# Extending the seven-product scheme in the FFN to hidden columns 4 to 7, with the matching order of weight units, output pieces and input sums

A Trainium2 kernel in Tile, reviewed for correctness before it was run.

## The reference

~~~python
import math
import jax, jax.numpy as jnp
from jax import lax
import numpy as np
D_MODEL = 1024
BATCH = 1
SEQ = 256
DEPTH = 2
N_MIXERS = 2
N_ATTN_LAYERS = (DEPTH + 1) // 2
N_SSM_LAYERS = DEPTH // 2
D_FF = 2816
ATTN_HEADS = 16
ATTN_HEAD_DIM = 64
KV_RANK = 256
IDX_HEADS = 8
IDX_HEAD_DIM = 64
TOPK_MAX = 256
Q_BLOCK = 128
ATTN_Q_DIM = ATTN_HEADS * ATTN_HEAD_DIM
ATTN_IN = ATTN_Q_DIM + KV_RANK + IDX_HEADS * IDX_HEAD_DIM + IDX_HEAD_DIM + IDX_HEADS
SSM_INNER = 2 * D_MODEL
SSM_HEAD_DIM = 64
SSM_HEADS = SSM_INNER // SSM_HEAD_DIM
SSM_GROUPS = 4
SSM_STATE = 128
SSM_CONV = 4
SSM_CHUNK = 128
SSM_CONV_DIM = SSM_INNER + 2 * SSM_GROUPS * SSM_STATE
SSM_IN = SSM_INNER + SSM_CONV_DIM + SSM_HEADS
DEEPNORM_ALPHA = (2.0 * DEPTH) ** 0.25
DEEPNORM_BETA = (8.0 * DEPTH) ** -0.25
LN_EPS = 1e-5
RMS_EPS = 1e-6
kernel_name = 'hybrid_dsa_ssd_macaron_deepnorm'
def layer_norm(x, g, b):
    xf = x.astype(jnp.float32)
    mu = jnp.mean(xf, -1, keepdims=True)
    var = jnp.mean(jnp.square(xf - mu), -1, keepdims=True)
    return ((xf - mu) * lax.rsqrt(var + LN_EPS) * g.astype(jnp.float32) + b.astype(jnp.float32)).astype(x.dtype)
def rms_norm(x, g):
    xf = x.astype(jnp.float32)
    ms = jnp.mean(jnp.square(xf), -1, keepdims=True)
    return (xf * lax.rsqrt(ms + RMS_EPS) * g.astype(jnp.float32)).astype(x.dtype)
def swiglu_ffn(x, w_in, w_out):
    gate, up = jnp.split(x @ w_in, 2, axis=-1)
    return (jax.nn.silu(gate) * up) @ w_out
def dsa_mixer(x, w_in, kv_norm_g, w_uk, w_uv, w_out):
    bsz, seq, _ = x.shape
    topk = min(TOPK_MAX, seq // 4)
    o1 = ATTN_Q_DIM
    o2 = o1 + KV_RANK
    o3 = o2 + IDX_HEADS * IDX_HEAD_DIM
    o4 = o3 + IDX_HEAD_DIM
    q, c_kv, q_idx, k_idx, w_idx = jnp.split(x @ w_in, [o1, o2, o3, o4], axis=-1)
    q = q.reshape(bsz, seq, ATTN_HEADS, ATTN_HEAD_DIM)
    c_kv = rms_norm(c_kv, kv_norm_g)
    q_idx = q_idx.reshape(bsz, seq, IDX_HEADS, IDX_HEAD_DIM)
    w_idx = w_idx * (IDX_HEADS ** -0.5)
    n_blk = seq // Q_BLOCK
    key_pos = jnp.arange(seq)
    def to_blocks(t):
        return jnp.moveaxis(t.reshape(bsz, n_blk, Q_BLOCK, *t.shape[2:]), 1, 0)
    def block(args):
        blk, q_b, qi_b, wi_b = args
        q_pos = blk * Q_BLOCK + jnp.arange(Q_BLOCK)
        s = jnp.einsum('bthd,bsd->bths', qi_b, k_idx).astype(jnp.float32) * (IDX_HEAD_DIM ** -0.5)
        score = jnp.einsum('bths,bth->bts', jax.nn.relu(s), wi_b.astype(jnp.float32))
        causal = key_pos[None, :] <= q_pos[:, None]
        score = jnp.where(causal[None], score, -jnp.inf)
        _, idx = lax.top_k(score, topk)
        valid = idx <= q_pos[None, :, None]
        c_sel = jax.vmap(lambda c, i: c[i])(c_kv, idx)
        q_abs = jnp.einsum('bthd,hdr->bthr', q_b, w_uk)
        logits = jnp.einsum('bthr,btkr->bthk', q_abs, c_sel).astype(jnp.float32) * (ATTN_HEAD_DIM ** -0.5)
        logits = jnp.where(valid[:, :, None, :], logits, -jnp.inf)
        p = jax.nn.softmax(logits, axis=-1).astype(c_sel.dtype)
        o_lat = jnp.einsum('bthk,btkr->bthr', p, c_sel)
        o = jnp.einsum('bthr,hrd->bthd', o_lat, w_uv)
        return o.reshape(bsz, Q_BLOCK, ATTN_Q_DIM)
    out = lax.map(block, (jnp.arange(n_blk), to_blocks(q), to_blocks(q_idx), to_blocks(w_idx)))
    out = jnp.moveaxis(out, 0, 1).reshape(bsz, seq, ATTN_Q_DIM)
    return out @ w_out
def ssd_scan(x, dt, a, b_in, c_in):
    bsz, seq, n_h, p_dim = x.shape
    nc = seq // SSM_CHUNK
    q_len = SSM_CHUNK
    g_n = SSM_GROUPS
    r_n = n_h // g_n
    xdt = (x.astype(jnp.float32) * dt[..., None]).reshape(bsz, nc, q_len, g_n, r_n, p_dim)
    a_dt = (dt * a).reshape(bsz, nc, q_len, g_n, r_n)
    a_cs_l = jnp.cumsum(a_dt, axis=2)
    a_cs = jnp.moveaxis(a_cs_l, 2, -1)
    bm = b_in.astype(jnp.float32).reshape(bsz, nc, q_len, g_n, SSM_STATE)
    cm = c_in.astype(jnp.float32).reshape(bsz, nc, q_len, g_n, SSM_STATE)
    seg = a_cs[..., :, None] - a_cs[..., None, :]
    tri = jnp.tril(jnp.ones((q_len, q_len), dtype=bool))
    decay = jnp.exp(jnp.where(tri, seg, -jnp.inf))
    cb = jnp.einsum('bclgn,bcsgn->bcgls', cm, bm)
    y_diag = jnp.einsum('bcgrls,bcsgrp->bclgrp', cb[:, :, :, None] * decay, xdt)
    decay_to_end = jnp.exp(a_cs_l[:, :, -1:] - a_cs_l)
    states = jnp.einsum('bclgn,bclgrp->bcgrpn', bm, xdt * decay_to_end[..., None])
    chunk_decay = jnp.exp(a_cs_l[:, :, -1])
    def step(h, inp):
        s_c, d_c = inp
        return h * d_c[..., None, None] + s_c, h
    h0 = jnp.zeros((bsz, g_n, r_n, p_dim, SSM_STATE), jnp.float32)
    _, prev = lax.scan(step, h0, (jnp.moveaxis(states, 1, 0), jnp.moveaxis(chunk_decay, 1, 0)))
    prev = jnp.moveaxis(prev, 0, 1)
    y_off = jnp.einsum('bclgn,bcgrpn->bclgrp', cm, prev) * jnp.exp(a_cs_l)[..., None]
    return (y_diag + y_off).reshape(bsz, seq, n_h, p_dim)
def ssd_mixer(x, w_in, conv_w, conv_b, dt_bias, a_log, d_skip, norm_g, w_out):
    bsz, seq, _ = x.shape
    z, xbc, dt = jnp.split(x @ w_in, [SSM_INNER, SSM_INNER + SSM_CONV_DIM], axis=-1)
    xbc_pad = jnp.pad(xbc, ((0, 0), (SSM_CONV - 1, 0), (0, 0)))
    conv = conv_b + xbc_pad[:, 0:seq] * conv_w[0]
    for k in range(1, SSM_CONV):
        conv = conv + xbc_pad[:, k:k + seq] * conv_w[k]
    xbc = jax.nn.silu(conv)
    xs, b_in, c_in = jnp.split(xbc, [SSM_INNER, SSM_INNER + SSM_GROUPS * SSM_STATE], axis=-1)
    xs = xs.reshape(bsz, seq, SSM_HEADS, SSM_HEAD_DIM)
    dt = jax.nn.softplus((dt + dt_bias).astype(jnp.float32))
    a = -jnp.exp(a_log.astype(jnp.float32))
    y = ssd_scan(xs, dt, a,
                 b_in.reshape(bsz, seq, SSM_GROUPS, SSM_STATE),
                 c_in.reshape(bsz, seq, SSM_GROUPS, SSM_STATE))
    y = y + xs.astype(jnp.float32) * d_skip.astype(jnp.float32)[:, None]
    yz = y.reshape(bsz, seq, SSM_INNER) * jax.nn.silu(z.astype(jnp.float32))
    yz = yz.reshape(bsz, seq, SSM_GROUPS, SSM_INNER // SSM_GROUPS)
    yz = yz * lax.rsqrt(jnp.mean(jnp.square(yz), -1, keepdims=True) + RMS_EPS)
    yz = (yz.reshape(bsz, seq, SSM_INNER) * norm_g.astype(jnp.float32)).astype(x.dtype)
    return yz @ w_out
def setup_inputs(seed: int = 0) -> dict:
    key = jax.random.key(seed)
    ks = jax.random.split(key, 20)
    f32 = jnp.float32
    D = D_MODEL
    nrm = lambda k, shape, s: jax.random.normal(k, shape, f32) * s
    x = jax.random.normal(ks[0], (BATCH, SEQ, D), f32)
    ln_g = 1.0 + nrm(ks[1], (DEPTH, 3, D), 0.02)
    ln_b = nrm(ks[2], (DEPTH, 3, D), 0.02)
    ffn1_w_in = nrm(ks[3], (DEPTH, D, 2 * D_FF), D ** -0.5)
    ffn1_w_out = nrm(ks[4], (DEPTH, D_FF, D), D_FF ** -0.5 * DEEPNORM_BETA)
    ffn2_w_in = nrm(ks[5], (DEPTH, D, 2 * D_FF), D ** -0.5)
    ffn2_w_out = nrm(ks[6], (DEPTH, D_FF, D), D_FF ** -0.5 * DEEPNORM_BETA)
    attn_w_in = nrm(ks[7], (N_ATTN_LAYERS, D, ATTN_IN), D ** -0.5)
    attn_kv_norm = 1.0 + nrm(ks[8], (N_ATTN_LAYERS, KV_RANK), 0.02)
    attn_w_uk = nrm(ks[9], (N_ATTN_LAYERS, ATTN_HEADS, ATTN_HEAD_DIM, KV_RANK), KV_RANK ** -0.5)
    attn_w_uv = nrm(ks[10], (N_ATTN_LAYERS, ATTN_HEADS, KV_RANK, ATTN_HEAD_DIM), KV_RANK ** -0.5)
    attn_w_out = nrm(ks[11], (N_ATTN_LAYERS, ATTN_Q_DIM, D), ATTN_Q_DIM ** -0.5 * DEEPNORM_BETA)
    ssm_w_in = nrm(ks[12], (N_SSM_LAYERS, D, SSM_IN), D ** -0.5)
    ssm_conv_w = nrm(ks[13], (N_SSM_LAYERS, SSM_CONV, SSM_CONV_DIM), SSM_CONV ** -0.5)
    ssm_conv_b = nrm(ks[14], (N_SSM_LAYERS, SSM_CONV_DIM), 0.01)
    dt0 = jnp.exp(jax.random.uniform(ks[15], (N_SSM_LAYERS, SSM_HEADS), f32,
                                     minval=math.log(1e-3), maxval=math.log(1e-1)))
    ssm_dt_bias = dt0 + jnp.log(-jnp.expm1(-dt0))
    ssm_a_log = jnp.log(jax.random.uniform(ks[16], (N_SSM_LAYERS, SSM_HEADS), f32, minval=1.0, maxval=16.0))
    ssm_d = 1.0 + nrm(ks[17], (N_SSM_LAYERS, SSM_HEADS), 0.02)
    ssm_norm_g = 1.0 + nrm(ks[18], (N_SSM_LAYERS, SSM_INNER), 0.02)
    ssm_w_out = nrm(ks[19], (N_SSM_LAYERS, SSM_INNER, D), SSM_INNER ** -0.5 * DEEPNORM_BETA)
    return {'x': x, 'ln_g': ln_g, 'ln_b': ln_b,
            'ffn1_w_in': ffn1_w_in, 'ffn1_w_out': ffn1_w_out,
            'ffn2_w_in': ffn2_w_in, 'ffn2_w_out': ffn2_w_out,
            'attn_w_in': attn_w_in, 'attn_kv_norm': attn_kv_norm,
            'attn_w_uk': attn_w_uk, 'attn_w_uv': attn_w_uv, 'attn_w_out': attn_w_out,
            'ssm_w_in': ssm_w_in, 'ssm_conv_w': ssm_conv_w, 'ssm_conv_b': ssm_conv_b,
            'ssm_dt_bias': ssm_dt_bias, 'ssm_a_log': ssm_a_log, 'ssm_d': ssm_d,
            'ssm_norm_g': ssm_norm_g, 'ssm_w_out': ssm_w_out}
def reference(x, ln_g, ln_b, ffn1_w_in, ffn1_w_out, ffn2_w_in, ffn2_w_out,
              attn_w_in, attn_kv_norm, attn_w_uk, attn_w_uv, attn_w_out,
              ssm_w_in, ssm_conv_w, ssm_conv_b, ssm_dt_bias, ssm_a_log, ssm_d,
              ssm_norm_g, ssm_w_out):
    for i in range(DEPTH):
        x = layer_norm(DEEPNORM_ALPHA * x + 0.5 * swiglu_ffn(x, ffn1_w_in[i], ffn1_w_out[i]), ln_g[i, 0], ln_b[i, 0])
        j = i // N_MIXERS
        if i % N_MIXERS == 0:
            m = dsa_mixer(x, attn_w_in[j], attn_kv_norm[j], attn_w_uk[j], attn_w_uv[j], attn_w_out[j])
        else:
            m = ssd_mixer(x, ssm_w_in[j], ssm_conv_w[j], ssm_conv_b[j], ssm_dt_bias[j],
                          ssm_a_log[j], ssm_d[j], ssm_norm_g[j], ssm_w_out[j])
        x = layer_norm(DEEPNORM_ALPHA * x + m, ln_g[i, 1], ln_b[i, 1])
        x = layer_norm(DEEPNORM_ALPHA * x + 0.5 * swiglu_ffn(x, ffn2_w_in[i], ffn2_w_out[i]), ln_g[i, 2], ln_b[i, 2])
    return x
_drawn_inputs = setup_inputs
def setup_inputs(seed=0):
    import zlib
    import numpy as np
    out = dict(_drawn_inputs(seed))
    spreads = {}
    factors = {'attn_kv_norm': 8.0, 'ssm_conv_b': 8.0, 'ssm_d': 8.0, 'ssm_norm_g': 8.0}
    for name, (base, spread) in spreads.items():
        noise = np.random.default_rng([zlib.crc32(name.encode()), seed]).standard_normal(out[name].shape)
        drawn = base * np.exp(spread * noise) if base else spread * noise
        out[name] = __import__('jax').numpy.asarray(drawn.astype(out[name].dtype))
    for name, factor in factors.items():
        out[name] = (out[name] * factor).astype(out[name].dtype)
    return out
~~~

## The kernel before

This version passed the check below.

Parts that the change does not touch are left out, as marked.

~~~python
from contextlib import ExitStack
import numpy as np
import concourse.bass as bass
import concourse.tile as tile
from concourse import mybir
from concourse._compat import with_exitstack
from concourse.masks import make_identity
F32 = mybir.dt.float32
F32R = mybir.dt.float32r
AF = mybir.ActivationFunctionType
ALU = mybir.AluOpType
AX = mybir.AxisListType
D = 1024
SEQ = 256
DEPTH = 2
DK = D // 128
FF = 2816
NJ = FF // 128
HEADS = 16
HD = 64
KVR = 256
IH = 8
TOPK = 64
INNER = 2048
SH = 32
SG = 4
ALPHA = (2.0 * DEPTH) ** 0.25
LN_EPS = 1e-5
RMS_EPS = 1e-6
MASKED = -1e30
TAKEN = -3e38
OQ, OC, OQI, OKI, OWI = 0, 1024, 1280, 1792, 1856
OZ, OXS, OB, OCC, ODT = 0, 2048, 4096, 4608, 5120
NA_ATTN = KVR + IH + HD
class Plan:
    def __init__(self):
        self.raws, self.forms = [], []
    def raw(self, a):
        self.raws.append(a)
        return len(self.raws) - 1
    def append(self, a):
        self.forms.append((self.raw(a), None, False))
        return self.forms[-1][0]
    def sum(self, r, other, dma=False):
        self.forms.append((r, other, dma))
WIDE = 2
LAG = 6
SEVEN = (8, 12, 16)
MOST = 2500
def ffn_steps():
    steps, j, o = [], 2 * WIDE, 0
    while j < NJ:
        kind, n = ('S', 4) if j in SEVEN else ('R', 1)
        j += n
        outs = list(range(o, min(o + 4, max(o, j - LAG))))
        o += len(outs)
        steps.append((kind, j - n, outs))
    assert o == NJ - LAG, o
    return steps
def ffn_units(ws, wi, wo, wide, lag, last=True):
    def colblk(c0):
        return wi[:, c0:c0 + 128]
    def ktile(blk):
        n = blk.shape[1]
        return blk.reshape(DK, 128, n).transpose(1, 0, 2)
    def out_unit(j):
        ws.append(wo[j * 128:(j + 1) * 128])
    for w in range(wide):
        j = 2 * w
        blk = np.concatenate([wi[:, j * 128:(j + 2) * 128], wi[:, FF + j * 128:FF + (j + 2) * 128]], axis=1)
        t = ktile(blk)
        for k in range(0, DK, 2):
            ws.append(t[:, k:k + 2].reshape(128, -1))
    def quarter(j, kh):
        blk = np.concatenate([wi[:, j * 128:(j + 2) * 128], wi[:, FF + j * 128:FF + (j + 2) * 128]], axis=1)
        t = ktile(blk)
        return [t[:, k:k + 2].reshape(128, -1) for k in (4 * kh, 4 * kh + 2)]
    for kind, j, outs in ffn_steps():
        if kind == 'S':
            outs = outs + [None] * (4 - len(outs))
            def out():
                o = outs.pop(0)
                if o is not None:
                    out_unit(o)
            b11 = [ws.append(a) for a in quarter(j, 0)]
            b12 = [ws.raw(a) for a in quarter(j + 2, 0)]
            for i in range(2):
                ws.sum(b11[i], b12[i])
            out()
            b22 = [ws.append(a) for a in quarter(j + 2, 1)]
            for i in range(2):
                ws.sum(b11[i], b22[i])
            out()
            for i in range(2):
                ws.sum(b12[i], b22[i], True)
            b21 = [ws.append(a) for a in quarter(j, 1)]
            out()
            for i in range(2):
                ws.sum(b11[i], b21[i], j < SEVEN[-1] or last)
            out()
        else:
            ws.append(ktile(colblk(j * 128)).reshape(128, -1))
            ws.append(ktile(colblk(FF + j * 128)).reshape(128, -1))
            for o in outs:
                out_unit(o)
    for j in range(NJ - lag, NJ):
        out_unit(j)
def a_units(ws, blk, per):
    t = blk.reshape(DK, 128, -1).transpose(1, 0, 2)
    for k in range(0, DK, per):
        n = min(per, DK - k)
        ws.append(t[:, k:k + n].reshape(128, -1))
def b_units(ws, wi, c0, n):
    for c in range(c0, c0 + n * 128, 128):
        ws.append(wi[:, c:c + 128].reshape(DK, 128, 128).transpose(1, 0, 2).reshape(128, -1))
def attn_units(ws, wi, uk, uv, wo):
    blk = np.concatenate([wi[:, OC:OC + KVR], wi[:, OWI:OWI + IH], wi[:, OKI:OKI + HD]], axis=1)
    a_units(ws, blk, 3)
    a_units(ws, wi[:, OQI:OQI + 512], 2)
    b_units(ws, wi, OQ, 4)
    ukt = uk.transpose(2, 0, 1).reshape(KVR, HEADS * HD)
    uvt = uv.transpose(1, 0, 2).reshape(KVR, HEADS * HD)
    for w in (ukt, uvt):
        for r in range(2):
            ws.append(w[r * 128:(r + 1) * 128])
    b_units(ws, wi, OQ + 512, 4)
    for k in range(8):
        ws.append(wo[k * 128:(k + 1) * 128])
def ssd_units(ws, wi, wo):
    def zcol(g):
        return wi[:, OZ + g * 512:OZ + (g + 1) * 512]
    def out(g, k0, k1):
        for k in range(4 * g + k0, 4 * g + k1):
            ws.append(wo[k * 128:(k + 1) * 128])
    def xs(g, i0, i1):
        b_units(ws, wi, OXS + g * 512 + i0 * 128, i1 - i0)
    blk = np.concatenate([wi[:, ODT:ODT + SH], zcol(0)], axis=1)
    a_units(ws, blk[:, :272], 3)
    a_units(ws, blk[:, 272:], 3)
    a_units(ws, zcol(1), 2)
    b_units(ws, wi, OB, 8)
    xs(0, 0, 4)
    for g in range(2):
        xs(g + 1, 0, 4)
        a_units(ws, zcol(g + 2), 2)
    for i in range(4):
        xs(3, i, i + 1)
        out(0, i, i + 1)
    for g in range(1, SG):
        out(g, 0, 4)
WARM = 3
FILL = 2
def all_units(v):
    ws = Plan()
    ffn_units(ws, v['ffn1_w_in'][0], v['ffn1_w_out'][0], WIDE, LAG)
    attn_units(ws, v['attn_w_in'][0], v['attn_w_uk'][0], v['attn_w_uv'][0], v['attn_w_out'][0])
    ffn_units(ws, v['ffn2_w_in'][0], v['ffn2_w_out'][0], WIDE, LAG, False)
    ffn_units(ws, v['ffn1_w_in'][1], v['ffn1_w_out'][1], WIDE, LAG, False)
    ssd_units(ws, v['ssm_w_in'][0], v['ssm_w_out'][0])
    ffn_units(ws, v['ffn2_w_in'][1], v['ffn2_w_out'][1], WIDE, LAG, False)
    return ws
class Weights:
    def __init__(self, nc, raw_tile, split_pool, src, widths, forms, slots, raws):
        self.nc, self.raw_tile, self.sp, self.src = nc, raw_tile, split_pool, src
        self.widths, self.forms, self.slots, self.raws = widths, forms, slots, raws
        self.offs = np.concatenate([[0], np.cumsum(np.array(widths) * 128)]).tolist()
        self.n, self.nraw = len(forms), len(widths)
        self.loaded = self.summed = self.made = self.done = self.dead = self.debt = 0
        self.defer = False
        self.scale = {}
        self.raw, self.hl, self.late = {}, {}, []
        self.uses = {}
        self.added, self.prior = set(), {}
        self.adds = [u for u, f in enumerate(forms) if f[2]]
        last = {}
        for u, f in enumerate(forms):
            self.prior[u] = last.get(f[0], (-1, None))
            last[f[0]] = (u, u)
            if f[1] is not None:
                last[f[1]] = (last.get(f[1], (-1, None))[0], u)
            for r in f[:2]:
                if r is not None:
                    self.uses[r] = self.uses.get(r, 0) + 1
    def parts(self, u):
        w = self.widths[self.forms[u][0]]
        return [(0, w // 2), (w // 2, w // 2)] if u == 0 else [(0, w)]
    def load(self):
        r = self.loaded
        w = self.widths[r]
        t = self.raw_tile("raw")
        for c, n in self.parts(0) if r == 0 else [(0, w)]:
            self.nc.sync.dma_start(t[:, c:c + n], bass.AP(tensor=self.src.tensor, offset=self.offs[r] + c,
                                                          ap=[[w, 128], [1, n]]))
        self.raw[r] = t
        self.loaded += 1
    def used(self, r):
        self.uses[r] -= 1
        if not self.uses[r]:
            self.raw.pop(r)
            self.dead += 1
    def owe(self, cols):
        self.debt += cols
# ... lines 203 to 217 left out
    def sum(self):
# ... lines 219 to 222 left out
        if other is not None and u not in self.added:
            held = [i for i, v in enumerate(self.late) if self.forms[v][0] == r]
            if held:
                self.lows(len(self.late) - 1 - held[-1])
            if dma:
                self.add(u)
# ... lines 229 to 232 left out
        self.summed += 1
    def sums(self, ahead=2):
        self.early()
        while self.summed < min(self.n, self.made + ahead):
# ... lines 237 to 242 left out
    def make(self, between=None):
# ... lines 244 to 249 left out
        h = self.sp.tile([128, 1024], F32R, name=f"wh{u}", tag="wh", bufs=self.slots)
        lo = self.sp.tile([128, 1024], F32R, name=f"wl{u}", tag="wl", bufs=self.slots)
# ... lines 252 to 267 left out
    def lows(self, keep=0):
        while len(self.late) > max(keep, 0):
            u = self.late.pop(0)
            h, lo = self.hl[u]
# ... lines 272 to 289 left out
    def pump(self, n=1, now=False, most=None):
# ... lines 291 to 300 left out
        else:
            self.sums()
    def get(self, u):
        while self.made <= u:
            assert self.made < self.done + self.slots, (u, self.done)
            self.make()
        if u in self.late:
            self.lows(len(self.late) - 1 - self.late.index(u))
        return self.hl[u]
    def retire(self, upto):
# ... lines 311 to 320 left out
def trunk_kernel(ctx: ExitStack, tc: tile.TileContext, widths, forms, x, ln_g, ln_b, wts, kvg, convp,
                 dt_bias, a_log, d_skip, norm_g, out):
    nc = tc.nc
    SLOTS, RAWS = 10, 4
    consts = ctx.enter_context(tc.tile_pool(name="consts", bufs=1))
    ring = ctx.enter_context(tc.tile_pool(name="ring", bufs=1))
    wk = ctx.enter_context(tc.tile_pool(name="wk", bufs=1))
    dram = ctx.enter_context(tc.tile_pool(name="dram", bufs=1, space=bass.MemoryType.DRAM))
    psum = ctx.enter_context(tc.tile_pool(name="psum", bufs=1, space=bass.MemoryType.PSUM))
# ... lines 330 to 334 left out
    def f4(s):
        return wk.tile([128, 1024], F32, name=nm(s), tag="f4", bufs=12)
    def f2(s):
        return wk.tile([128, 512], F32, name=nm(s), tag="f2", bufs=9)
    def f1(s):
        return wk.tile([128, 256], F32, name=nm(s), tag="f1", bufs=6)
    def r2(s):
        return wk.tile([128, 512], F32R, name=nm(s), tag="r2", bufs=10)
    def tiny(s, n=32):
        return wk.tile([128, n], F32, name=nm(s), tag=f"tiny{n}", bufs=14 if n == 32 else 4)
    def consts_w(s):
        return wk.tile([128, 64], F32, name=nm(s), tag="sp" + s, bufs=1)
    def pmm():
        return psum.tile([128, 512], F32, name=nm("pmm"), tag="pmm", bufs=2)
    spare = [0]
    def pspare(n):
# ... lines 351 to 354 left out
        return psum.tile([128, 512], F32, name=nm("psp"), tag=f"acc{a}{b}", bufs=1)
    def ptr():
        return psum.tile([128, 512], F32, name=nm("ptr"), tag="ptr", bufs=2)
    W = Weights(nc, f4, ring, wts, widths, forms, SLOTS, RAWS)
    xs_ = [consts.tile([128, D], F32, name=f"x{t}") for t in range(2)]
# ... lines 360 to 370 left out
    half = consts.tile([128, 1], F32, name="half")
    nc.vector.memset(half, 0.5)
    nc.scalar.activation(half, half, AF.Silu)
    ident = consts.tile([128, 128], F32, name="ident")
# ... lines 375 to 380 left out
    tri = consts.tile([128, 128], F32, name="tri")
# ... lines 382 to 384 left out
    after = consts.tile([128, 128], F32, name="after")
# ... lines 386 to 388 left out
    cbias = consts.tile([128, 128], F32, name="cbias")
# ... lines 390 to 392 left out
    mhalf = consts.tile([128, 1], F32, name="mhalf")
    nc.gpsimd.memset(mhalf, -0.5)
    kvg_sb = consts.tile([128, 2], F32, name="kvg_sb")
    nc.gpsimd.dma_start(kvg_sb, kvg)
    convp_sb = consts.tile([128, 5, 24], F32, name="convp_sb")
    nc.gpsimd.dma_start(convp_sb, convp)
    dtb = consts.tile([128, SH], F32, name="dtb")
    nc.gpsimd.dma_start(dtb, bcast_rows(dt_bias, 0, SH))
    al = consts.tile([128, SH], F32, name="al")
    nc.gpsimd.dma_start(al, bcast_rows(a_log, 0, SH))
    ng_sb = consts.tile([128, 16], F32, name="ng_sb")
    nc.gpsimd.dma_start(ng_sb, norm_g)
    dsk = consts.tile([128, SH], F32, name="dsk")
# ... lines 406 to 420 left out
    class XT:
        def __init__(self, ff=False):
            self.ff, self.ps, self.forms = ff, {}, {}
            self.HL = wk.tile([128, DK, 2 * SEQ], F32R, name=nm("xT"), tag="xT", bufs=1)
            self.H, self.L = self.HL[:, :, :SEQ], self.HL[:, :, SEQ:]
        def fill(self, t, hfs=(0, 1)):
            for hf in hfs:
                if self.ff:
                    ps = self.ps[t, hf] = psum.tile([128, 512], F32, name=nm("pxT"), tag=f"acc{t}{hf}", bufs=1)
# ... lines 430 to 436 left out
        def sums(self, i):
# ... lines 438 to 440 left out
            def high(name, o):
                self.forms[name] = [wk.tile([128, 512], F32R, name=nm("xf"), tag="f2", bufs=9) for _ in range(2)]
# ... lines 443 to 466 left out
        def side(self, name):
            if name in self.forms:
                H, L = self.forms[name]
                return lambda k: (H[:, k * 128:(k + 1) * 128], L[:, k * 128:(k + 1) * 128])
            t, c = int(name[1]) - 1, int(name[2]) - 1
            sl = slice(t * 128, (t + 1) * 128)
            return lambda k: (self.H[:, 4 * c + k, sl], self.L[:, 4 * c + k, sl])
    def load_ln(i):
        g, b = f4("lng"), f4("lnb")
# ... lines 476 to 516 left out
    def accs(only=None):
        return {t: [psum.tile([128, 512], F32, name=nm("acc"), tag=f"acc{t}{h}", bufs=1) for h in range(2)]
                for t in range(2) if only in (None, t)}
    def proj_a(ps, xT, t, u0, n, per, retire, k0=0, k1=DK):
        for k in range(k0, k1):
            H, L = W.get(u0 + k // per)
# ... lines 523 to 526 left out
                W.retire(u0 + k // per + 1)
    def proj_b(ps, xT, u, retire=True):
        H, L = W.get(u)
        for k in range(DK):
            c = slice(k * 128, (k + 1) * 128)
            mm3(ps, H[:, c], L[:, c], xT.H[:, k, :], xT.L[:, k, :], k == 0, k == DK - 1)
        if retire:
            W.retire(u + 1)
    def proj_w(ps, xT, u):
        H, L = W.get(u)
        for k in range(DK):
            nc.tensor.matmul(ps, H[:, k * 128:(k + 1) * 128], xT.HL[:, k, :], start=k == 0, stop=False)
        for k in range(DK):
            nc.tensor.matmul(ps[:, :SEQ], L[:, k * 128:(k + 1) * 128], xT.H[:, k, :], start=False, stop=k == DK - 1)
        W.retire(u + 1)
    def out_k(acc, t, lh, ll, u, first, last):
        H, L = W.get(u)
        for hf in range(2):
            c = slice(hf * 512, (hf + 1) * 512)
            mm3(acc[t][hf], lh, ll, H[:, c], L[:, c], first, last)
    def tail(acc, c, gb, ks, u, lhs, first, last, hook=None, early=0, ff=False):
        n = len(ks)
        nxt = None
        m = 0 if last else n - 3
        order = [[(i, hf) for hf in range(2) for i in range(n)],
                 [(i, hf) for i in range(m) for hf in range(2)] + [(i, hf) for hf in range(2) for i in range(m, n)]]
        W.highs(8)
        W.lows()
        for t in range(2):
            for s, (i, hf) in enumerate(order[t]):
                if s == n and not t and hook:
                    hook()
                if s == n + FILL and t and not last:
                    nxt = XT(ff)
                    nxt.fill(0)
                H, L = W.get(u + i)
                if t and hf and last:
                    continue
                cs = slice(hf * 512, (hf + 1) * 512)
                mm3(acc[t][hf], *lhs(ks[i], t), H[:, cs], L[:, cs], first and i == 0, i == n - 1)
                if t and hf:
                    W.free(u + i)
                    if s < 2 * n - 2:
                        W.highs()
                        if s < n + FILL - early:
                            W.lows()
            rest = None
            if t and last:
                rest = pmm()[:, :256]
                for q, ps in enumerate((acc[t][1][:, :256], rest)):
                    ws = slice(512 + q * 256, 768 + q * 256)
                    for i, k in enumerate(ks):
                        H, L = W.get(u + i)
                        mm3(ps, *lhs(k, t), H[:, ws], L[:, ws], q == 1 and i == 0, i == n - 1)
            if t:
                W.lows(len(W.late) - 2)
            layernorm(t, acc[t], c, gb, last, rest, (lambda: W.lows(len(W.late) - 1)) if t and not last else None)
            if not t:
                W.highs(8)
                W.lows()
        return nxt
    def ffn(xT, u0, ln_i, first=False, last=False, ff=False):
        W.raws = 7
        W.defer = False
        W.debt = 0
        u = u0
        hH, hL = {}, {}
        for w in range(WIDE):
            hH[w], hL[w] = r2("hH"), r2("hL")
        queue = []
        def later(f, d=1):
            while len(queue) < d:
                queue.append([])
            queue[d - 1].append(f)
        def items():
            for f in queue.pop(0) if queue else []:
                f()
        def step(n=2):
            items()
            W.pump(n, most=MOST)
        def tr(t, w, h):
            pt = psum.tile([128, 512], F32, name=nm("pht"), tag=f"acc1{t}", bufs=1) if w < WIDE else ptr()
            for i in range(2):
                nc.tensor.transpose(pt[:, i * 128:(i + 1) * 128], h[:, i * 128:(i + 1) * 128], ident)
            v = pt[:, :256].rearrange("p (j t) -> p j t", j=2)
            sl = (slice(None), slice(None), slice(t * 128, (t + 1) * 128))
            H, L = [a[w].rearrange("p (j t) -> p j t", j=2)[sl] for a in (hH, hL)]
            nc.scalar.copy(H, v)
            return lambda: nc.vector.tensor_sub(L, v, H.bitcast(F32))
        def glu(t, w, c, sil=None):
            g, h = (c[:, :256], c[:, 256:]) if sil is None else (sil, f1("h"))
            nc.scalar.activation(g, c[:, :256], AF.Silu)
            def mul():
                nc.vector.tensor_mul(h, c[:, 256:], g)
                W.owe(800)
                later(lambda: later(tr(t, w, h)), 4 if w < WIDE and not first else 2)
            later(mul)
        def wide(t, w, ps, k0, k1):
            proj_a(ps, xT, t, u + 4 * w, 512, 2, t == 1, k0, k1)
        if first:
            W.make(between=lambda: xT.fill(0, [0]))
            warm_up(WARM)
            xT.fill(1, [0])
            for w in range(WIDE):
                ps = [ptr(), ptr()] if w else [pmm(), pmm()]
                for k in range(0, DK, 2):
                    for t in range(2):
                        if (w, k, t) == (0, 0, 1):
                            W.pump(1, now=True)
                        if (w, k) == (0, 2):
                            xT.fill(t, [1])
                            W.pump(1 + 2 * t, now=True)
                        if (w, k, t) == (0, 4, 1):
                            W.pump(3, now=True)
                        wide(t, w, ps[t], k, k + 2)
                    if w:
                        items()
                        W.pump(1, now=True)
                for t in range(2):
                    glu(t, w, ps[t], f1("sil"))
                if not w:
                    for i in range(8):
                        later(lambda i=i: xT.sums(i), 1 + i)
        else:
            for t in range(2):
                for w in range(WIDE):
                    ps = pmm()
                    if t:
                        for k in range(0, DK, 2):
                            wide(t, w, ps, k, k + 2)
                            if k % 4:
                                W.product()
                            if k + 2 < DK:
                                step(1)
                            W.defer = True
                    else:
                        wide(t, w, ps, 0, 5)
                        items()
                        if w == WIDE - 1:
                            W.lows()
                            xT.fill(1)
                            for i in range(8):
                                later(lambda i=i: xT.sums(i), 1 + i)
                        wide(t, w, ps, 5, DK)
                        items()
                    glu(t, w, ps, f1("sil"))
                    if t:
                        step(1)
        W.defer = True
        u += 4 * WIDE
        acc = {}
        def lhs(j, t):
            s = slice((j % 2) * 256 + t * 128, (j % 2) * 256 + (t + 1) * 128)
            return hH[j // 2][:, s], hL[j // 2][:, s]
        def out_pieces(jjs):
            nonlocal u
            for jj in jjs:
                if not acc:
                    acc.update(accs())
                for t in range(2):
                    out_k(acc, t, *lhs(jj, t), u, jj == 0, False)
                W.product()
                u += 1
                W.retire(u)
                step()
        def product(ps, name, first):
            nonlocal u
            side = xT.side(name)
            for k in range(4):
                H, L = W.get(u + k // 2)
                c = slice((k % 2) * 512, (k % 2 + 1) * 512)
                mm3(ps, *side(k), H[:, c], L[:, c], first and not k, k == 3, not first)
            u += 2
            W.product()
            W.retire(u)
        def one(j):
            nonlocal u
            bank = pmm if j % 2 == 0 else ptr
            if j % 2 == 0:
                hH[j // 2], hL[j // 2] = r2("hH"), r2("hL")
            H, L = [a[j // 2][:, (j % 2) * 256:(j % 2 + 1) * 256] for a in (hH, hL)]
            g, h = f1("gate"), f1("h")
            def half(o):
                nonlocal u
                ps = bank()
                proj_w(ps, xT, u)
                W.product()
                u += 1
                nc.scalar.copy(o, ps[:, SEQ:])
                return lambda: nc.vector.tensor_add(o, ps[:, :SEQ], o)
            def mul():
                nc.vector.tensor_mul(h, h, g)
                W.owe(1400)
                later(lambda: nc.scalar.copy(H, h))
                later(lambda: nc.vector.tensor_sub(L, h, H.bitcast(F32)), 2)
            later(half(g))
            step()
            later(lambda: nc.scalar.activation(g, g, AF.Silu))
            later(half(h))
            later(mul, 2)
            step()
        def seven(j, outs):
            outs = outs + [None] * (4 - len(outs))
            def out():
                o = outs.pop(0)
                if o is not None:
                    out_pieces([o])
            w = j // 2
            for i in (w, w + 1):
                hH[i], hL[i] = r2("hH"), r2("hL")
            X, Y, Z = pmm(), pmm(), None
            c1, c2 = f4("c1"), f4("c2")
            p1, u2, u3, y5 = c1[:, :512], c1[:, 512:], c2[:, :512], c2[:, 512:]
            def c12():
                nc.vector.tensor_sub(u2, Y, u2)
                W.owe(600)
                later(lambda: glu(0, w + 1, u2))
            def c22():
                nc.vector.tensor_sub(y5, y5, u3)
                W.owe(600)
                later(lambda: glu(1, w + 1, y5))
            def c11():
                nc.vector.tensor_add(p1, Z, p1)
                W.owe(600)
                later(lambda: glu(0, w, p1))
            product(X, "A11", True)
            product(Y, "Q1", True)
            nc.scalar.copy(p1, X)
            nc.scalar.copy(y5, Y)
            step(4)
            out()
            product(Y, "Q4", False)
            step()
            product(X, "S2", False)
            nc.scalar.copy(u2, X)
            later(c12)
            step()
            out()
            product(X, "S3", False)
            nc.scalar.copy(u3, X)
            later(c22)
            step()
            Z = ptr()
            product(Z, "A12", True)
            later(c11)
            step()
            out()
            product(X, "A22", False)
            glu(1, w, X, f1("sil"))
            step()
            out()
        for kind, j, outs in ffn_steps():
            W.raws = 9 if j < 18 else 7
            if kind == 'S':
                seven(j, outs)
            else:
                one(j)
                out_pieces(outs)
        while queue:
            items()
        gb = load_ln(ln_i)
        return u + LAG, tail(acc, 0.5, gb, list(range(NJ - LAG, NJ)), u, lhs, False, last, ff=ff)
    def attention(xT, u, ln_i):
        kiT = f1("kiT")
        cT = [r2("cT") for _ in range(2)]
        qiT = f4("qiT")
        lt, ki, qs, ss = {}, {}, {}, {}
        uq = u + 3
        def latent(t):
            ps = pmm()
            proj_a(ps[:, :NA_ATTN], xT, t, u, NA_ATTN, 3, t == 1)
            lt[t] = f2("lt")
            nc.scalar.copy(lt[t][:, :NA_ATTN], ps[:, :NA_ATTN])
            sq = f1("sq")
            ss[t] = tiny("ss")
            nc.scalar.activation(sq, lt[t][:, :KVR], AF.Square, accum_out=ss[t][:, 0:1])
        def latent_norm(t):
            nc.vector.tensor_scalar(ss[t][:, 1:2], ss[t][:, 0:1], 1.0 / KVR, None, op0=ALU.mult)
            rc = rsqrt_pool(ss[t][:, 1:2], RMS_EPS)
            ki[t] = f1("ki")
            nc.vector.tensor_copy(ki[t][:, :128].rearrange("p (a d) -> p a d", a=2),
                                  lt[t][:, KVR + IH:NA_ATTN][:, None, :].to_broadcast([128, 2, HD]))
            wi = lt[t][:, KVR:KVR + IH]
            nc.vector.tensor_scalar(wi, wi, IH ** -0.5, None, op0=ALU.mult)
            nc.vector.tensor_scalar(lt[t][:, :KVR], lt[t][:, :KVR], rc, None, op0=ALU.mult)
        def qi_wide(t, k0, k1, ps):
            proj_a(ps, xT, t, uq, 512, 2, t == 1, k0, k1)
            if k1 == DK:
                qs[t] = f2("qs")
                nc.scalar.copy(qs[t], ps)
        def latent_tr(t):
            ts_ = slice(t * 128, (t + 1) * 128)
            pt = ptr()
            for i in range(2):
                nc.tensor.transpose(pt[:, i * 128:(i + 1) * 128], lt[t][:, i * 128:(i + 1) * 128], ident)
            nc.tensor.transpose(pt[:, 256:384], ki[t][:, :128], ident)
            cf = f1("cf")
            for i in range(2):
                nc.vector.tensor_scalar(cf[:, i * 128:(i + 1) * 128], pt[:, i * 128:(i + 1) * 128],
                                        kvg_sb[:, i:i + 1], None, op0=ALU.mult)
            nc.vector.tensor_copy(kiT[:, ts_], pt[:, 256:384])
            cv = [c.rearrange("p (r s) -> p r s", r=2)[:, :, ts_] for c in cT]
            cfv = cf.rearrange("p (r s) -> p r s", r=2)
            nc.scalar.copy(cv[0], cfv)
            nc.vector.tensor_sub(cv[1], cfv, cv[0].bitcast(F32))
        def qi_tr(t):
            pt = ptr()
            for i in range(4):
                nc.tensor.transpose(pt[:, i * 128:(i + 1) * 128], qs[t][:, i * 128:(i + 1) * 128], ident)
            nc.scalar.copy(qiT.rearrange("p (k t) -> p k t", k=4)[:, :, t * 128:(t + 1) * 128],
                           pt.rearrange("p (k t) -> p k t", k=4))
        latent(0)
        ps = pmm()
        qi_wide(0, 0, 7, ps)
        xT.fill(1)
        latent_norm(0)
        qi_wide(0, 7, DK, ps)
        latent(1)
        latent_tr(0)
        W.raws = 4
        W.defer = True
        W.pump(3)
        ps = pmm()
        qi_wide(1, 0, 4, ps)
        qi_tr(0)
# ... lines 852 to 913 left out
        def k_pair(m2):
            ps = pspare(2)
            for i in range(2):
                m = 2 * m2 + i
                for r in range(2):
                    H, L = W.get(uk + r)
# ... lines 920 to 923 left out
        def v_half(t, hf):
            ps = pspare(2)
            c = slice(hf * 512, (hf + 1) * 512)
            for r in range(2):
                H, L = W.get(uv + r)
                s = slice(r * 256 + t * 128, r * 256 + (t + 1) * 128)
                mm3(ps, cT[0][:, s], cT[1][:, s], H[:, c], L[:, c], r == 0, r == 1)
            nc.scalar.copy(v[t][:, c], ps)
        sums = [tiny("sums") for _ in range(2)]
        rsum = [tiny("rsum") for _ in range(2)]
        oT, po, lgs, pTs = {}, {}, {}, {}
        def pair_heads(t, hf, b):
            return head_banks(8, 512 // (128 * (t + 1)), 8 * hf)[2 * b:2 * b + 2]
        def logits(t, hf, b, now=True):
            hss = pair_heads(t, hf, b)
            nk, per = 128 * (t + 1), len(hss[0])
            bank = pmm if t else lambda: pspare(2)
            ps = [bank(), bank()]
            for i in range(per):
# ... lines 943 to 951 left out
            for q in range(2):
# ... lines 953 to 957 left out
                if now:
                    exps(t, hss[q], lg[q], mx)
            return lambda: [exps(t, hss[q], lg[q], mx) for q in range(2)]
        def exps(t, hs, lg, mx):
            nk = 128 * (t + 1)
            for i, h in enumerate(hs):
                c = slice(i * nk, (i + 1) * nk)
                nc.scalar.activation(lg[:, c], lg[:, c], AF.Exp, bias=mx[:, h:h + 1], scale=-1.0,
                                     accum_out=sums[t][:, h:h + 1])
        def normalise(t, hf, b):
            hss = pair_heads(t, hf, b)
            nk = 128 * (t + 1)
            s = slice(hss[0][0], hss[1][-1] + 1)
            nc.vector.reciprocal(rsum[t][:, s], sums[t][:, s])
            for q in range(2):
                for i, h in enumerate(hss[q]):
# ... lines 974 to 985 left out
        def pv(t, hf, b):
            hss = pair_heads(t, hf, b)
            if not b:
                po[t, hf] = psum.tile([128, 512], F32, name=nm("po"), tag=f"acc1{hf}", bufs=1)
            pT = pTs.pop((t, hf, b))
            for i in range(len(hss[0])):
                for kt in range(t + 1):
                    for q in range(2):
# ... lines 994 to 1001 left out
        def lhs(k, t):
            s = slice((k % 4) * 128, (k % 4 + 1) * 128)
            H, L = oT[t, k // 4]
            return H[:, s], L[:, s]
        def out_part(k, hf, t):
            if not acc:
                acc.update(accs(0))
            H, L = W.get(uo + k)
# ... lines 1010 to 1091 left out
        acc[1] = [psum.tile([128, 512], F32, name=nm("acc"), tag="acc10", bufs=1)]
        for k in range(2):
            out_part(k, 0, 1)
        pv(1, 1, 1)
        layernorm(0, acc[0], 1.0, gb, mid=lambda: W.lows(len(W.late) - 1), pre=lambda: o_split(1, 1))
        for k in range(2, 4):
            out_part(k, 0, 1)
        acc[1].append(psum.tile([128, 512], F32, name=nm("acc"), tag="acc11", bufs=1))
        for k in range(4):
            out_part(k, 1, 1)
            W.retire(uo + k + 1)
            W.highs()
        W.lows(len(W.late) - 1)
        for hf in range(2):
            for k in range(4, 8):
# ... lines 1107 to 1111 left out
                if hf:
                    W.retire(uo + k + 1)
                    if k < 6:
                        W.highs()
        layernorm(1, acc[1], 1.0, gb, mid=lambda: W.lows(1))
        return uo + 8, nxt
    def ssd(xT, u, ln_i):
# ... lines 1119 to 1122 left out
        scr = dram.tile([2, SH, 128], F32, name="scr")
# ... lines 1124 to 1172 left out
        def z0(t, c):
# ... lines 1174 to 1180 left out
            if c == 0:
                nc.scalar.copy(dtr[:, t * 32:(t + 1) * 32], ps[:, :32])
                return lambda: nc.scalar.activation(zs[0][:, t * 512:t * 512 + 240], ps[:, 32:272], AF.Silu)
            return lambda: nc.scalar.activation(zs[0][:, t * 512 + 240:t * 512 + 512], ps[:, :272], AF.Silu)
        zps, turn = {}, [0]
        def xbank():
            turn[0] += 1
            return psum.tile([128, 512], F32, name=nm("pxs"), tag=("acc00", "acc01", "acc10")[turn[0] % 3], bufs=1)
        def z_half(g, t, i, uu):
# ... lines 1190 to 1192 left out
            for k in range(4 * i, 4 * i + 4):
                H, L = W.get(uu + k // 2)
# ... lines 1195 to 1266 left out
        def x_tok(t, g):
            if t:
                pt = ptr()
            elif g < 3:
                pt = psum.tile([128, 512], F32, name=nm("pxt"), tag="acc11", bufs=1)
# ... lines 1272 to 1315 left out
        def xs_tile(g, i, uu):
# ... lines 1317 to 1321 left out
            o = wk.tile([128, 256], F32, name=nm("xsT"), tag="xsT", bufs=5)
# ... lines 1323 to 1325 left out
        def out_piece(k, uu):
            if not acc:
                acc.update(accs())
            for t in range(2):
                H, L = yT[k // 4, t]
# ... lines 1331 to 1377 left out
        for g in range(SG):
            if g < 2:
                f = [lambda i=i: xs_tile(g + 1, i, u + i) for i in range(4)]
                f += [lambda t=t, i=i: (z_half(g + 2, t, i, u + 4), W.pump(1)) for t in range(2) for i in range(2)]
            elif g == 2:
                x3 = [lambda i=i: xs_tile(3, i, u + 2 * i) for i in range(4)]
                o0 = [lambda i=i: out_piece(i, u + 2 * i + 1) for i in range(4)]
                f = [x3[0], x3[1], o0[0], x3[2], o0[1], x3[3], o0[2], o0[3]]
            else:
                f = [lambda i=i: out_piece(4 + i, u + i) for i in range(6)]
            f[0]()
            if g:
# ... lines 1390 to 1434 left out
        def lhs(k, t):
            H, L = yT[k // 4, t]
# ... lines 1437 to 1448 left out
_ARGS = ['x', 'ln_g', 'ln_b', 'wts', 'kvg', 'convp', 'dt_bias', 'a_log', 'd_skip', 'norm_g']
def kernel(**inputs):
# ... lines 1451 to 1467 left out
    for name in _ARGS:
        a = np.ascontiguousarray(host[name])
        arrays[f"in_{name}_dram"] = a
        args.append(nc.dram_tensor(f"in_{name}_dram", a.shape, _mybir.dt.from_np(a.dtype),
                                   kind="ExternalInput").ap())
    args.append(nc.dram_tensor("out_0_dram", (1, SEQ, D), _mybir.dt.from_np(np.dtype('float32')),
# ... lines 1474 to 1479 left out
~~~

## The change

The FFN already computes three groups of four hidden tiles with seven block products instead of eight. This version adds a fourth group that starts at tile 4, directly after the two wide blocks, and so replaces four ordinary steps. The first group has only two output pieces to place, so both the host plan and the kernel now put the empty places first and the pieces last. In the first FFN the eight sums of the transposed input are queued two per turn, so that they are ready when the first group starts.

~~~diff
--- before.py
+++ after.py
@@ -44,9 +44,9 @@
     def sum(self, r, other, dma=False):
         self.forms.append((r, other, dma))
 WIDE = 2
 LAG = 6
-SEVEN = (8, 12, 16)
+SEVEN = (4, 8, 12, 16)
 MOST = 2500
 def ffn_steps():
     steps, j, o = [], 2 * WIDE, 0
     while j < NJ:
@@ -76,9 +76,9 @@
         t = ktile(blk)
         return [t[:, k:k + 2].reshape(128, -1) for k in (4 * kh, 4 * kh + 2)]
     for kind, j, outs in ffn_steps():
         if kind == 'S':
-            outs = outs + [None] * (4 - len(outs))
+            outs = [None] * (4 - len(outs)) + outs
             def out():
                 o = outs.pop(0)
                 if o is not None:
                     out_unit(o)
@@ -645,9 +645,9 @@
                 for t in range(2):
                     glu(t, w, ps[t], f1("sil"))
                 if not w:
                     for i in range(8):
-                        later(lambda i=i: xT.sums(i), 1 + i)
+                        later(lambda i=i: xT.sums(i), 1 + i // 2)
         else:
             for t in range(2):
                 for w in range(WIDE):
                     ps = pmm()
@@ -725,9 +725,9 @@
             later(half(h))
             later(mul, 2)
             step()
         def seven(j, outs):
-            outs = outs + [None] * (4 - len(outs))
+            outs = [None] * (4 - len(outs)) + outs
             def out():
                 o = outs.pop(0)
                 if o is not None:
                     out_pieces([o])
~~~

## The check

The check is the build for the chip, then a run in the instruction-level simulator with its race detector on. The run must end, and the outputs must be finite and agree with the reference within bounds. The ways it can end:

A. it passes
B. a data race: two accesses to the same memory (SBUF, PSUM or DRAM) that nothing orders, a PSUM bank conflict among them
C. a semaphore race: a wait that different increments can meet, or an increment or clear that is not ordered with a wait and can change what the wait sees
D. deadlock or hang: instructions wait on each other for ever, whether the build finds the cycle, the simulator stops, or the run times out
E. NaN or inf turns up in an output or on the way
F. wrong values: finite, but they differ from the reference by more than the check allows
G. a read of memory that was never written or still holds another tile's data, or an access out of bounds
H. the build refuses the kernel: no space, an operand or instruction that the hardware rules do not allow, or a check of the builder such as low-precision accumulation
I. the chip stops the program with an error

## The review, before the run

**Step list.** With `SEVEN = (4, 8, 12, 16)`, `ffn_steps` gives S4 [0,1], S8 [2..5], S12 [6..9], S16 [10..13], R20 [14], R21 [15]. The end value is o = 16 = `NJ - LAG`, so the assert holds.

**Weight order.** The plan emits b11, b11+b12, out, b22, b11+b22, out, b12+b22, b21, out, b11+b21, out. `seven` consumes A11, Q1, out, Q4, S2, out, S3, A12, out, A22, out. Both sides pad with `[None] * (4 - len(outs)) + outs`, so `u` stays aligned. `j < SEVEN[-1]` still means j < 16.

**Input sums before their first use.** `side("Q1")` needs its form written by then.
- First FFN: `1 + i // 2` uses four turns. Block w=1 calls `items()` exactly four times, so sums 6 and 7 run at k=6, before S4. The old spacing would have left half of them unrun.
- Other FFNs: after the `later` calls there is one `items()` at t=0. Then come four `step(1)` calls per w at t=1, nine turns in all against eight needed.

**Hidden tiles before `out_pieces`, and the shared banks.** This place deserves the least trust. `tr` for w < WIDE writes tag `acc1{t}`, and `accs()` takes the same banks and holds them to the end of the FFN. A transpose after `accs()` could never get a slot.
- Other FFNs: `mul` of glu(1,1) runs in the last wide `step(1)`, and `tr(1,1)` comes four turns later. Those turns are the steps after Q1, Q4, S2 and S3. The low-part subtraction runs in the step after A12, and the first real `out()` follows. It fits by one turn, and only because the empty places come first.
- First FFN: `mul` runs at `step(4)`, both transposes after S2, the subtractions after S3. This is safe.
- Pieces 0 and 1 read only `hH[0]` and `hL[0]`, complete by S4's first step. S8 reads pieces 4 and 5 from `hH[2]`. Its last transpose runs in S8's first step, and its subtraction in the step of piece 2.
- Every `tr` call comes after the input sums that read an earlier tile of the same bank. So no cycle forms.

**r2, 10 slots.** S4 brings the total to 8. S8 brings it to 12, but `hH[0]` and `hL[0]` are released by pieces 0 and 1. S12 reuses tiles 1 and 2, S16 tiles 3 and 4, and R20 tile 5. Every release precedes its need.

**f4, 12 slots.** At most 9 raws plus `c1`, `c2` make 11. Two consecutive groups can overlap briefly, as groups 8, 12 and 16 already did. The old `c2` is released at the fourth out without needing new tiles.

**Lookahead with `W.raws = 7`.** Units of S4 can now be made during the wide phase. b11, b12 and b22 need six raws at once. b12 and b22 die once S3 is made, so seven suffice. In `tail` and at the end of attention, the visible `highs()` counts stop at the eight wide units. No sum in place is pulled into the older phase there.

**wh/wl, 10 slots.** `product` retires after two units, so the assert in `get` holds.

**In-place sums.** `sum` calls `lows` when the raw still owes its low part. DMA sums wait on `prior`. The pattern equals the three older groups.

**PSUM.** X, Y and Z use the same start and stop flags as before. Two `pmm` and two `ptr` banks are free after the wide `mul` calls. f2 holds the same eight form tiles, only used earlier. No new tag is added, so SBUF size is unchanged.

**Numerics.** Seven-product columns grow from 12 to 16 of 22. The extra rounding is of the same kind and a little larger. The only sharp effect would be a flipped top-64 choice after the first FFN.

The bodies of `pump`, `highs` and `early` are not shown, which leaves some doubt.

A 82%, B 1%, C 1%, D 5%, E 1%, F 5%, G 3%, H 2%, I 0%

Forecast: A

## The result

The version passed the check. It also gave the right result on a Trainium2 chip.

## An earlier try

An earlier version of this change deadlocked:

~~~text
DeadlockException: Deadlock detected!
Tile pht_66_492 (needed by I-493, InstMatmult from kernel.py::610) is waiting for a slot of tag 'acc10' of pool 'psum' (bufs=1); all of that tag's slots are held by acc_62_450.
Tile raw_71_532 (needed by I-533, InstDMACopy from kernel.py::192) is waiting for a slot of tag 'f4' of pool 'wk' (bufs=12); all of that tag's slots are held by c1_56_398, c2_57_399, raw_19_178, raw_21_197, raw_24_226, raw_58_428, raw_59_430, raw_64_468, raw_65_470, raw_68_502, raw_69_504, raw_70_530.
If the tiles on a line above must be live at the same time, raise bufs= for their tag or give some of them another tag.
  line 1475, in kernel: with _tile.TileContext(nc) as tc:
~~~

From that version to this one:

~~~diff
--- before.py
+++ after.py
@@ -71,19 +71,19 @@
         t = ktile(blk)
         for k in range(0, DK, 2):
             ws.append(t[:, k:k + 2].reshape(128, -1))
     def quarter(j, kh):
         blk = np.concatenate([wi[:, j * 128:(j + 2) * 128], wi[:, FF + j * 128:FF + (j + 2) * 128]], axis=1)
         t = ktile(blk)
         return [t[:, k:k + 2].reshape(128, -1) for k in (4 * kh, 4 * kh + 2)]
     for kind, j, outs in ffn_steps():
         if kind == 'S':
-            outs = outs + [None] * (4 - len(outs))
+            outs = [None] * (4 - len(outs)) + outs
             def out():
                 o = outs.pop(0)
                 if o is not None:
                     out_unit(o)
             b11 = [ws.append(a) for a in quarter(j, 0)]
             b12 = [ws.raw(a) for a in quarter(j + 2, 0)]
             for i in range(2):
                 ws.sum(b11[i], b12[i])
             out()
@@ -720,19 +720,19 @@
                 later(lambda: nc.scalar.copy(H, h))
                 later(lambda: nc.vector.tensor_sub(L, h, H.bitcast(F32)), 2)
             later(half(g))
             step()
             later(lambda: nc.scalar.activation(g, g, AF.Silu))
             later(half(h))
             later(mul, 2)
             step()
         def seven(j, outs):
-            outs = outs + [None] * (4 - len(outs))
+            outs = [None] * (4 - len(outs)) + outs
             def out():
                 o = outs.pop(0)
                 if o is not None:
                     out_pieces([o])
             w = j // 2
             for i in (w, w + 1):
                 hH[i], hL[i] = r2("hH"), r2("hL")
             X, Y, Z = pmm(), pmm(), None
             c1, c2 = f4("c1"), f4("c2")
~~~

## Which parts matter

Each of these was run through the same check:

- the change without its part at lines 48 to 48 (from `SEVEN = (8, 12, 16)`) of the kernel before: passed the check
- the change without its part at lines 80 to 80 (from `outs = outs + [None] * (4 - len(outs))`) of the kernel before: gave wrong values ("output 0 (1, 256, 1024): relative error 1.099e+00 (under 2e-2 is asked for); farthest at (0, 241, 850): 2.945263147354126 for -2.6407852172851562")
- the change without its part at lines 649 to 649 (from `later(lambda i=i: xT.sums(i), 1 + i)`) of the kernel before: was refused by the build ("IndexError: string index out of range /   line 781, in ffn: seven(j, outs) /   line 758, in seven: product(Y, "Q4", False)")

## Why

**What changes in the schedule.** With tile 4 added to `SEVEN`, `ffn_steps` gives the group at 4 the pieces [0, 1]. The groups at 8, 12 and 16 get four pieces each, and the two single steps get 14 and 15, so o ends at 16 = `NJ - LAG`. Only the group at 4 has fewer than four pieces, so only there does the padding matter. The run that kept `(8, 12, 16)` with the rest of the change passed, so those parts do not disturb the older groups.

**Banks acc10 and acc11.** `tr` for the wide tiles writes `tag=f"acc1{t}"`. The first `out_pieces` calls `acc.update(accs())`, which takes the same banks, one slot each, through `tail`.

In the first FFN, `mul` for w = 1 runs in `step(4)` after Q1. The transpose comes two turns later and the subtraction one after that. With `outs = [None] * (4 - len(outs)) + outs`, the turns are the steps after Q1, Q4, S2 and S3. The transposes therefore run after S2, the subtractions after S3, and piece 0 only after A12. In the other FFNs the last transpose, `tr(1, 1)`, runs after S3 and its subtraction after A12, directly before piece 0. That margin is one turn.

The earlier try decides this point. It padded at the end, so piece 0 came right after `step(4)`. In code order the holder, an accumulator of tag `acc10`, comes first. The waiter, the `pht` tile, comes later, in the step after Q4. The waiter must belong to the first FFN: it needs t = 0, and in the other FFNs `tr(0, 1)` runs in the fifth of the eight turns of the t = 1 wide phase.

The wait has no way out. The accumulator on `acc10` belongs to t = 1 and must still add pieces 2 and 3, which read the t = 1 half of `hH[1]`. That half is filled from `tr(1, 1)`, which by code order waits in the same way for `acc11`, held by the other accumulator of t = 1. By the same count the old padding would also block `tr(1, 1)` in the other FFNs (not run).

**Weight stream.** The host plan and `seven` must place the pieces identically, because `u` only counts units. The run with the old padding in the plan alone built and ended with a relative error of 1.099e+00. Counting the sixteen units of the group at 4, the plan then puts piece 0 at position 4, where the kernel takes the first half of Q4. Positions 4 to 15 are shifted, and both orders end at 16, so the stream lines up again afterwards. Quarters and output pieces are both 1024 columns wide, so nothing in shape or count could complain. The opposite mismatch, new padding in the plan only, was not run.

**Input sums in the first FFN.** Block w = 1 calls `items()` four times. `1 + i // 2` uses turns 1 to 4, so all eight sums are issued before the group at 4. With `1 + i` only sums 0 to 3 are issued there, and `step(4)` adds one more. The run without this part found Q1 but failed at `product(Y, "Q4", False)`. `side` did not find "Q4" in `forms`, fell through to `int(name[2])`, and a two-letter name has no third character. The other FFNs have nine turns for eight sums and keep the old spacing.

**Not settled.** The f4 margin is not pinned. The earlier try lists all twelve slots held, by `c1`, `c2` and ten raws, but in a stalled build; the passing runs show only that no permanent wait arises. Bodies such as `pump`, `highs` and parts of `sum` are left out, so the ordering of the in-place sums rests on the pass, not on lines read. The added rounding of the fourth group is bounded only by the check.

## On a chip

This version gave the right result on a Trainium2 chip. The Trainium skill's page "PSUM — Partial Sum Buffer" says a kernel starts with whatever the previous kernel on that core left; the body of `mm3`, which would show how the start flags reach the matmuls issued through it, is left out.

## The review in hindsight

The forecast was right, and the deciding step was the count of turns under "Hidden tiles before `out_pieces`, and the shared banks": "A transpose after `accs()` could never get a slot", followed by "It fits by one turn, and only because the empty places come first." The earlier try deadlocked on a transpose placed after `accs()`, there in the first FFN, and the review had counted both kinds of FFN separately. The remarks on `u` staying aligned and on the old spacing leaving sums unrun match the two runs that failed with a part left out.

One step was too firm: "At most 9 raws plus `c1`, `c2` make 11." It takes `W.raws` as a bound on occupied slots. The shown `used` drops a raw in building order, while its slot is held until its readers have run. The earlier try's message lists ten raws beside `c1` and `c2`. That was a stalled build and this version passed, so the conclusion stands, but the claimed spare slot is not shown.

## What to carry to other kernels

When a step moves earlier in a software pipeline, count the turns until every deferred action it depends on, separately for each branch that fills the queue; here the first FFN had four turns before the group, and the old spacing spread the sums over eight. If temporary tiles share a one-slot PSUM tag with long-lived accumulators, place the last temporary use before the first accumulator write in code order. If the host packs a stream that the kernel consumes by counter, change both orders together, because units of equal width and equal total count let a mismatch build and end with finite wrong values.
